# A change to a kernel

A Trainium2 kernel in raw Bass. Each change is traced through the code before it is run; then its result is given, and at the end why.

## The inputs

From the reference program:

~~~python
D_MODEL = 1024
BATCH = 1
SEQ = 1024
DEPTH = 2
DEC_BATCH = 8
DEC_SEQ = 4
PAST_LEN = 512
PAGE_SIZE = 128
N_MIXERS = 2
N_ATTN_LAYERS = (DEPTH + 1) // 2
N_CONV_LAYERS = DEPTH // 2
N_HEADS = 16
HEAD_DIM = D_MODEL // N_HEADS
N_KV_HEADS = 4
ROT_DIM = HEAD_DIM // 4
ROPE_THETA = 500000.0
IDX_HEADS = 8
IDX_DIM = 64
TOPK_MAX = 256
Q_BLOCK = 128
CONV_WIDTH = 3
D_FF = -(-8 * D_MODEL // (3 * 256)) * 256
EPS = 1e-6
Q_COLS = N_HEADS * HEAD_DIM
KV_COLS = N_KV_HEADS * HEAD_DIM
IQ_COLS = IDX_HEADS * IDX_DIM
ATTN_IN = Q_COLS + 2 * KV_COLS + IQ_COLS + IDX_DIM + IDX_HEADS
kernel_name = "dsa_shortconv_adaln_hybrid_step"
_drawn_inputs = setup_inputs
def setup_inputs(seed: int = 0) -> dict:
    key = jax.random.key(seed)
    ks = jax.random.split(key, 24)
    n_pages = PAST_LEN // PAGE_SIZE
    n_phys = (5 * DEC_BATCH * n_pages + 3) // 4
    def nrm(k, shape, scale=1.0):
        return scale * jax.random.normal(k, shape, jnp.float32)
    page_table = jax.random.permutation(ks[8], n_phys)[:DEC_BATCH * n_pages]
    page_table = page_table.reshape(DEC_BATCH, n_pages).astype(jnp.int32)
    return {
        "x_prompt": nrm(ks[0], (BATCH, SEQ, D_MODEL)),
        "x_sample": nrm(ks[1], (DEC_BATCH, DEC_SEQ, D_MODEL)),
        "c_prompt": nrm(ks[2], (BATCH, D_MODEL)),
        "c_sample": nrm(ks[3], (DEC_BATCH, D_MODEL)),
        "cache_k": nrm(ks[4], (N_ATTN_LAYERS, n_phys, PAGE_SIZE, N_KV_HEADS, HEAD_DIM)),
        "cache_v": nrm(ks[5], (N_ATTN_LAYERS, n_phys, PAGE_SIZE, N_KV_HEADS, HEAD_DIM)),
        "cache_kidx": nrm(ks[6], (N_ATTN_LAYERS, n_phys, PAGE_SIZE, IDX_DIM)),
        "state_conv": nrm(ks[7], (N_CONV_LAYERS, DEC_BATCH, CONV_WIDTH - 1, D_MODEL)),
        "page_table": page_table,
        "ada_w": nrm(ks[9], (DEPTH, D_MODEL, 6 * D_MODEL), 0.5 * D_MODEL ** -0.5),
        "ada_b": nrm(ks[10], (DEPTH, 6 * D_MODEL), 0.02),
        "norm1_g": 1.0 + nrm(ks[11], (DEPTH, D_MODEL), 0.02),
        "norm2_g": 1.0 + nrm(ks[12], (DEPTH, D_MODEL), 0.02),
        "final_g": 1.0 + nrm(ks[13], (D_MODEL,), 0.02),
        "attn_w_in": nrm(ks[14], (N_ATTN_LAYERS, D_MODEL, ATTN_IN), D_MODEL ** -0.5),
        "attn_w_out": nrm(ks[15], (N_ATTN_LAYERS, Q_COLS, D_MODEL), Q_COLS ** -0.5),
        "conv_w_in": nrm(ks[16], (N_CONV_LAYERS, D_MODEL, 3 * D_MODEL), D_MODEL ** -0.5),
        "conv_k": nrm(ks[17], (N_CONV_LAYERS, CONV_WIDTH, D_MODEL), CONV_WIDTH ** -0.5),
        "conv_w_out": nrm(ks[18], (N_CONV_LAYERS, D_MODEL, D_MODEL), D_MODEL ** -0.5),
        "ffn_w_gu": nrm(ks[19], (DEPTH, D_MODEL, 2 * D_FF), D_MODEL ** -0.5),
        "ffn_w_down": nrm(ks[20], (DEPTH, D_FF, D_MODEL), D_FF ** -0.5),
    }
def setup_inputs(seed=0):
    import zlib
    import numpy as np
    out = dict(_drawn_inputs(seed))
    spreads = {}
    factors = {'norm2_g': 6.551, 'final_g': 2.712, 'state_conv': 2.874}
    for name, (base, spread) in spreads.items():
        noise = np.random.default_rng([zlib.crc32(name.encode()), seed]).standard_normal(out[name].shape)
        drawn = base * np.exp(spread * noise) if base else spread * noise
        out[name] = __import__('jax').numpy.asarray(drawn.astype(out[name].dtype))
    for name, factor in factors.items():
        out[name] = (out[name] * factor).astype(out[name].dtype)
    return out
~~~

## The kernel

This version passes the check below. Parts that the changes do not touch are left out, as marked.

~~~python
from contextlib import ExitStack
import concourse.bass as bass
from concourse import mybir
F32 = mybir.dt.float32
F32R = mybir.dt.float32r
BF16 = mybir.dt.bfloat16
I32 = mybir.dt.int32
ACT = mybir.ActivationFunctionType
ALU = mybir.AluOpType
AX_X = mybir.AxisListType.X
P = 128
D = 1024
KT = D // P
SEQ = 1024
NB = 8
DS = 4
NS = NB * DS
T = SEQ + NS
NCH = 3
CH = T // NCH
# ... lines 21 to 34 left out
WR = 4
# ... lines 36 to 40 left out
SEG = {}
# ... lines 42 to 45 left out
UP0 = {}
_at = 0
for _name, _n in (("proj", N_PROJ), ("ffn0", N_FFN), ("conv", N_CONV), ("ffn1", N_FFN)):
    UP0[_name] = _at
    _at += _n
MM0 = {"proj": 0, "ffn0": 54, "conv": 54 + 6 * FT, "ffn1": 54 + 6 * FT + 9 * KT}
IT0 = {"out": 0, "ffn0": 3 * KT, "conv": 3 * KT + 3 * FT, "ffn1": 6 * KT + 3 * FT}
CK0 = {"out": 0, "ffn0": KT // 2, "conv": KT // 2 + FT // 2, "ffn1": KT + FT // 2}
def program(nc, x_prompt, x_sample, c_prompt, c_sample, cache_k, cache_v, cache_kidx, state_conv, page_table,
            ada_w, ada_b, norm1_g, norm2_g, final_g, attn_w_in, attn_w_out, conv_w_in, conv_k, conv_w_out,
            ffn_w_gu, ffn_w_down, k_ident, k_rot, k_cos, k_sin, k_causal, k_causal_s, k_bitf, k_biti,
            k_rep_i, k_sel_i, k_head, k_rep_a,
            y_prompt, y_sample, k_prompt, v_prompt, ki_prompt, conv_prompt, k_sample, v_sample, ki_sample,
            conv_sample):
    y_scr = nc.dram_tensor("y_scratch", [P, KT, T], F32, kind="Internal").ap()
    q_scr = nc.dram_tensor("q_scratch", [P, 12, T], F32, kind="Internal").ap()
    with ExitStack() as ctx:
        def sem(name):
            return ctx.enter_context(nc.semaphore(name))
        def sb(name, shape, dt=F32):
            return ctx.enter_context(nc.sbuf_tensor(name, shape, dt))
        def layout(*specs):
            with ExitStack() as inner:
                return [inner.enter_context(nc.sbuf_tensor(n, s, d)) for n, s, d in specs]
        ident = sb("ident", [P, P])
        rotm = sb("rotm", [P, P])
        ones = sb("ones", [P, P])
        vc = sb("vc", [P, 168])
        vec_b = vc[:, 0:96]
        vec_g = sb("vec_g", [P, 64])
        cT = vc[:, 96:168]
        uc = vc[:, 0:144].rearrange("p (k c) -> p k c", k=KT)
        sT = sb("sT", [P, KT, 2 * NB])
        mod = sb("mod", [P, 96, 9])
        gsc = sb("gsc", [P, 4, KT, 9])
        wraw = sb("wraw", [P, WR, KT, P])
        uhi = sb("uhi", [P, WR, KT, P], F32R)
        ulo = sb("ulo", [P, WR, KT, P], F32R)
        (y, hhi, hlo, draw, dhi, dlo, ahi, alo, sg, af, ssum, rstd, tsm, ub) = layout(
            ("y", [P, KT, T], F32), ("hhi", [P, KT, T], F32R), ("hlo", [P, KT, T], F32R),
# ... lines 86 to 91 stand in the diff
            ("_1", [P, KT, T], F32), ("_2", [P, 2 * KT, T], F32), ("kT", [P, 2, T], F32), ("kw", [P, T], F32),
            ("v_tok", [P, 9, 256], F32), ("wi_tok", [P, 9, 8], F32), ("ropeC", [P, T], F32), ("ropeS", [P, T], F32),
            ("psg", [P, 2, CH], F32), ("paf", [P, 2, CH], F32), ("pss", [P, CH], F32), ("prs", [P, CH], F32),
            ("qc_r", [P, 2, CH], F32), ("qst", [P, 3, CH], F32))
        (qiT, s_all, oT, Pb, PT, o_tok, cm, qcur, _3, _4, _5, _6, kiB, junk, qstage, s_smp, bv) = layout(
            ("qiT", [P, 4, T], F32), ("s_all", [P, 4224], F32), ("oT", [P, KT, T], F32), ("Pb", [P, 4, SEQ], F32),
            ("PT", [P, 2, SEQ], F32), ("o_tok", [P, D], F32), ("cm", [P, SEQ], F32), ("qcur", [P, 2, P], F32),
            ("_3", [P, 2, T], F32), ("_4", [P, T], F32), ("_5", [P, 9, 256], F32), ("_6", [P, 9, 8], F32),
            ("kiB", [P, T], F32), ("junk", [P, 4224 + LS], BF16), ("qstage", [P, KT, P], F32),
            ("s_smp", [P, LS], F32), ("bv", [P, 256], F32))
        (_7, relu, _8, Kr, Vr, xr, KTs, kxT, Ps, PTs, relS, qiS, qS, repa, repi, selis, vnew, qSr) = layout(
            ("_7", [P, KT, T], F32), ("relu", [P, 2, SEQ], F32), ("_8", [P, KT * T - 2 * SEQ], F32),
            ("Kr", [P, NPG, 256], F32), ("Vr", [P, NPG, 256], F32), ("xr", [P, NPG, 64], F32),
            ("KTs", [P, 2, LS], F32), ("kxT", [P, LS], F32), ("Ps", [P, LS], F32), ("PTs", [P, 5, P], F32),
            ("relS", [P, LS], F32), ("qiS", [64, NB, 8, DS], F32), ("qS", [P, KT, NS], F32),
            ("repa", [NS, P], F32), ("repi", [NS, 2, P], F32), ("selis", [P, 2, NS], F32), ("vnew", [DS, 256], F32),
            ("qSr", [P, 2, NB, 4 * DS], F32))
        pb = [ctx.enter_context(nc.psum_tensor(f"bank{i}", [P, 512], F32)) for i in range(0)]
        PS = ctx.enter_context(nc.psum_tensor("PS", [P, 8, 512], F32))
        bank = [PS[:, i, :] for i in range(8)]
# ... lines 112 to 117 stand in the diff
        w_loaded = [sem(f"w_loaded{i}") for i in range(WR)]
        wq_loaded = [sem(f"wq_loaded{i}") for i in range(WR)]
        d_loaded = [sem(f"d_loaded{i}") for i in range(2)]
        ada_mm, ada_read, gsc_rdy = sem("ada_mm"), sem("ada_read"), sem("gsc_rdy")
        up_hi, up_lo, up_mm = sem("up_hi"), sem("up_lo"), sem("up_mm")
        dn_hi, dn_lo, dn_mm, y_upd, y_tmp = sem("dn_hi"), sem("dn_lo"), sem("dn_mm"), sem("y_upd"), sem("y_tmp")
        silu_rdy, act_f, act_hi, act_lo = sem("silu_rdy"), sem("act_f"), sem("act_hi"), sem("act_lo")
        n_sq, n_add, n_stat, n_ms, n_rt, n_rs = (sem(f"n_{x}") for x in ("sq", "add", "stat", "ms", "rt", "rs"))
        n_t, n_sm, n_h, n_hi, n_lo = (sem(f"n_{x}") for x in ("t", "sm", "h", "hi", "lo"))
        rq_rdy, rot_mm, ts_rdy, qc_rdy, fin_rdy = (sem(x) for x in ("rq_rdy", "rot_mm", "ts_rdy", "qc_rdy", "fin_rdy"))
        q_stored = [sem(f"q_stored{i}") for i in range(3)]
        v_rdy, wi_row, tok_mm, tok_rdy, wi_rdy = (sem(x) for x in ("v_rdy", "wi_row", "tok_mm", "tok_rdy", "wi_rdy"))
        kv_stored = [sem(f"kv_stored{i}") for i in range(2)]
        vs_stored = sem("vs_stored")
        out_stored = sem("out_stored")
        x_part = [sem(f"x_part{i}") for i in range(5)]
        xa_evac, qi_loaded, kib_rdy = sem("xa_evac"), sem("qi_loaded"), sem("kib_rdy")
        ada_stg, ada_turn, mod_rdy = sem("ada_stg"), sem("ada_turn"), sem("mod_rdy")
        att_loaded, page_loaded = sem("att_loaded"), sem("page_loaded")
        qs_rdy, wir_mm, wir_rdy = sem("qs_rdy"), sem("wir_mm"), sem("wir_rdy")
        qsr_rdy = sem("qsr_rdy")
        kx_loaded, kx_mm, kx_rdy, sdot_mm, sdot_rdy, ssc_mm = (sem(x) for x in (
            "kx_loaded", "kx_mm", "kx_rdy", "sdot_mm", "sdot_rdy", "ssc_mm"))
        dot_mm, relu_rdy, score_rdy, sel = sem("dot_mm"), sem("relu_rdy"), sem("score_rdy"), sem("sel")
        mask_s_rdy, mask_rdy = sem("mask_s_rdy"), sem("mask_rdy")
        ks_loaded, vs_loaded, vn_loaded, rep_loaded, qs_loaded = (sem(x) for x in (
            "ks_loaded", "vs_loaded", "vn_loaded", "rep_loaded", "qs_loaded"))
        kst_mm, kst_rdy, ksn_rdy, ss_mm, ss_max, ss_neg, ss_exp, st_mm, st_ev, sv_mm, so_inv, so_rdy, sot_mm, sot_rdy = (
            sem(x) for x in ("kst_mm", "kst_rdy", "ksn_rdy", "ss_mm", "ss_max", "ss_neg", "ss_exp", "st_mm", "st_ev",
                             "sv_mm", "so_inv", "so_rdy", "sot_mm", "sot_rdy"))
        q_loaded, qcur_rdy, s_mm, p_max, p_neg, p_exp, tpa_mm, tpb_mm, eva, evb, pv_mm, r_inv, o_rdy = (
            sem(x) for x in ("q_loaded", "qcur_rdy", "s_mm", "p_max", "p_neg", "p_exp", "tpa_mm", "tpb_mm", "eva",
                             "evb", "pv_mm", "r_inv", "o_rdy"))
        ot_mm, ota, otb = sem("ot_mm"), sem("ota"), sem("otb")
        cv, cu_rdy, fin_mm, fin_ev, co_mm, co_ev = (sem(x) for x in ("cv", "cu_rdy", "fin_mm", "fin_ev", "co_mm", "co_ev"))
        fin_eva = sem("fin_eva")
        def after(eng, s, v):
            if not isinstance(v, int) or v > 0:
                eng.wait_ge(s, v)
        def chunk(n):
            return slice(CH * n, CH * (n + 1))
        def load_w(sp, seg, k, src, per=0, it=None, cols=P, free=None):
            n = SEG[seg] + k
            if free is not None:
                after(sp, *free)
            sp.dma_start(wraw[:, n % WR, :, 0:cols], src).then_inc(w_loaded[n % WR], 16)
        def raw_count(seg, k, per=0, it=None):
            n = SEG[seg] + k
            c = 16 * (n // WR + 1)
            return (n % WR, c if it is None else it * (4 * per) + c)
        def split_hi(act, seg, k, mm_free, per=0, it=None, cols=P):
            u = UP0[seg] + k
            slot, cnt = raw_count(seg, k, per, it)
            act.wait_ge(w_loaded[slot], cnt)
            if seg == "proj" and k < 8:
                act.wait_ge(wq_loaded[slot], 16 * (k // WR + 1))
            after(act, up_mm, mm_free)
            act.activation(uhi[:, u % WR, :, 0:cols], wraw[:, slot, :, 0:cols], ACT.Copy).then_inc(up_hi, 1)
        def split_lo(pool, seg, k, per=0, it=None, cols=P):
            u = UP0[seg] + k
            slot = (SEG[seg] + k) % WR
            after(pool, up_hi, u + 1 if it is None else it * per + u + 1)
            pool.tensor_tensor(ulo[:, u % WR, :, 0:cols], wraw[:, slot, :, 0:cols],
                               uhi[:, u % WR, :, 0:cols].bitcast(F32), ALU.subtract).then_inc(up_lo, 1)
        def product(pe, out, whi, wlo, xhi, xlo, count):
            n = 0
            for kt in range(count):
                for w, x in ((whi, xhi), (whi, xlo), (wlo, xhi)):
                    last = pe.matmul(out, w(kt), x(kt), start=(n == 0), stop=(n == 3 * count - 1))
                    n += 1
            return last
        def up_product(pe, out, slot, n, cols=P):
            return product(pe, out, lambda kt: uhi[:, slot, kt, 0:cols], lambda kt: ulo[:, slot, kt, 0:cols],
                           lambda kt: hhi[:, kt, chunk(n)], lambda kt: hlo[:, kt, chunk(n)], KT)
        def ada_src(m, it=None, per=0):
            return m
        def grp(g, i):
            return g if i is None else i * 2 + g
# ... lines 196 to 219 stand in the diff
            act.activation(mod[:, bass.ds(at, 4), :], bank[5][:, 0:36].rearrange("p (m c) -> p m c", m=4), ACT.Copy)\
                .then_inc(ada_read, 1)
        def dve_bias(dve, m0, m1, groups, count):
            dve.wait_ge(ada_read, groups)
            dve.tensor_tensor(mod[:, m0:m1, :], mod[:, m0:m1, :],
                              vec_b[:, m0:m1].unsqueeze(2).to_broadcast([P, m1 - m0, 9]), ALU.add).then_inc(mod_rdy, 1)
            dve.wait_ge(mod_rdy, count)
        def part(layer, which, ft=None):
            m = 48 * layer + 8 * which
            return mod[:, m:m + 8, :] if ft is None else mod[:, m + ft, :]
        NORM_SG = {0: (psg, paf, pss, prs)}
        def nbufs(q):
            return NORM_SG.get(q, (sg, af, ssum, rstd))
        def act_squares(act, q, n, ft, ready):
            b = nbufs(q)[0]
            k = (3 * q + n) * KT + ft
            ready(act, n, ft)
            after(act, n_add, k - 1)
            act.activation(b[:, k % 2, :], y[:, ft, chunk(n)], ACT.Square).then_inc(n_sq, 1)
        def dve_add(dve, q, n, ft):
            b, _, s, _ = nbufs(q)
            k = (3 * q + n) * KT + ft
            dve.wait_ge(n_sq, k + 1)
            if ft == 0:
                after(dve, n_stat, 3 * q + n)
                dve.tensor_copy(s[:], b[:, k % 2, :]).then_inc(n_add, 1)
            else:
                dve.wait_ge(n_add, k)
                dve.tensor_tensor(s[:], s[:], b[:, k % 2, :], ALU.add).then_inc(n_add, 1)
        def pe_stat(pe, q, n):
            pe.wait_ge(n_add, (3 * q + n + 1) * KT)
            after(pe, n_ms, 3 * q + n)
            pe.matmul(bank[4][:, 0:CH], ones[:], nbufs(q)[2][:], start=True, stop=True).then_inc(n_stat, 1)
        def dve_ms(dve, q, n):
            r = nbufs(q)[3]
            dve.wait_ge(n_stat, 3 * q + n + 1)
            after(dve, n_t, (3 * q + n) * KT)
            dve.tensor_scalar(r[:], bank[4][:, 0:CH], 1.0 / D, EPS, ALU.mult, ALU.add).then_inc(n_ms, 1)
        def act_root(act, q, n):
            r = nbufs(q)[3]
# ... lines 260 to 267 left out
        def dve_norm(dve, q, n, ft):
# ... lines 269 to 276 left out
            if n == 2 and q < 4:
# ... lines 278 to 281 left out
                g = gsc[:, q, ft, 1:9].unsqueeze(2).to_broadcast([P, NB, DS])
                sh = part(lay, pt, ft)[:, 1:9].unsqueeze(2).to_broadcast([P, NB, DS])
# ... lines 284 to 286 left out
        def act_norm(act, q, n, ft):
# ... lines 288 to 297 left out
            act.activation(hhi[:, ft, chunk(n)], a[:, k % 2, :], ACT.Copy).then_inc(n_hi, 1)
# ... lines 299 to 310 left out
        def act_split_d(act, c):
            for b in range(2):
                act.wait_ge(d_loaded[b], c * 16 + 16)
                after(act, dn_mm, c * 24)
                act.activation(dhi[:, b, :], draw[:, b, :], ACT.Copy).then_inc(dn_hi, 1)
# ... lines 316 to 320 left out
        def pe_down(pe, c, items, n, m0=0, m1=KT):
            for m in range(m0, m1):
# ... lines 323 to 328 left out
                product(pe, bank[6 + g % 2][:, 0:CH], lambda kt: dhi[:, kt, m * P:m * P + P],
                        lambda kt: dlo[:, kt, m * P:m * P + P], lambda kt: ahi[:, kt, chunk(n)],
                        lambda kt: alo[:, kt, chunk(n)], 2).then_inc(dn_mm, 1)
        def dve_down(dve, c, gate, n, m):
# ... lines 333 to 342 left out
            dve.tensor_tensor(tsm[:], b[:, PC:CH].rearrange("p (b t) -> p b t", t=DS),
                              gate(m)[:, 1:9].unsqueeze(2).to_broadcast([P, NB, DS]), ALU.mult).then_inc(y_tmp, 1)
            dve.wait_ge(y_tmp, c * 16 + (2 * m + 2))
            dve.tensor_tensor(y[:, m, SEQ:T], y[:, m, SEQ:T], tsm[:].rearrange("p b t -> p (b t)"), ALU.add)\
# ... lines 347 to 380 left out
            dve_ms(dve, q, 0)
            dve_recip(dve, q, 0)
            for m in range(KT):
                dve_down(dve, c, gate, 2, m)
                dve_add(dve, q, 1, m)
                dve_norm(dve, q, 0, m)
            dve_ms(dve, q, 1)
            dve_recip(dve, q, 1)
            for m in range(KT):
                dve_add(dve, q, 2, m)
                dve_norm(dve, q, 1, m)
            dve_ms(dve, q, 2)
            dve_recip(dve, q, 2)
            for m in range(KT):
                dve_norm(dve, q, 2, m)
        def act_final(act, n, ft):
            k = (12 + n) * KT + ft
            act.wait_ge(n_t, k + 1)
            act.activation(y[:, ft, chunk(n)], af[:, k % 2, :], ACT.Copy, scale=vec_g[:, 32 + ft:33 + ft])\
                .then_inc(n_h, 1)
        def sp_start(sp):
            sp.dma_start(ident[:], k_ident).then_inc(const_loaded, 16)
            sp.dma_start(vst[0:96, 0, :], ada_b.rearrange("l (m p) -> (l m) p", p=P)).then_inc(vec_loaded, 16)
            sp.dma_start(vst[0:16, 1, :], norm1_g.rearrange("l (m p) -> (l m) p", p=P)).then_inc(vec_loaded, 16)
            sp.dma_start(vst[16:32, 1, :], norm2_g.rearrange("l (m p) -> (l m) p", p=P)).then_inc(vec_loaded, 16)
            sp.dma_start(vst[32:40, 1, :], final_g.rearrange("(m p) -> m p", p=P)).then_inc(vec_loaded, 16)
            sp.dma_start(vst[40:64, 1, :], conv_k.rearrange("l j (m p) -> (l j m) p", p=P)).then_inc(vec_loaded, 16)
            sp.dma_start(vst[0:8, 2, :], c_prompt.rearrange("b (m p) -> (b m) p", p=P)).then_inc(vec_loaded, 16)
            sp.dma_start(vst[8:72, 2, :], c_sample.rearrange("b (m p) -> (b m) p", p=P)).then_inc(vec_loaded, 16)
            sp.dma_start(stst[0:2 * NB, :], state_conv.rearrange("l b c d -> (l b c) d")).then_inc(vec_loaded, 16)
            xp = x_prompt.rearrange("o (t p) d -> p (o t) d", p=P)
            for i in range(4):
                sp.dma_start(xst[:, 2 * i:2 * i + 2, :], xp[:, 2 * i:2 * i + 2, :]).then_inc(x_part[i], 16)
            sp.dma_start(xst[0:NS, 8, :], x_sample.rearrange("b t d -> (b t) d")).then_inc(x_part[4], 16)
            for k in range(ADA0):
                load_w(sp, "ada0", k, ada_block(k), free=(ada_mm, k - WR + 1))
            sp.dma_start(rotm[:], k_rot).then_inc(const_loaded, 16)
            sp.wait_ge(x_evac, 9)
            sp.wait_ge(xa_evac, 8)
            sp.dma_start(ropeC[:], k_cos).then_inc(const_loaded, 16)
# ... lines 421 to 427 stand in the diff
            pe.transpose(bank[0][:, 0:96], vst[0:96, 0, :], ident[0:96, 0:96])
            pe.transpose(bank[0][:, 96:160], vst[0:64, 1, :], ident[0:64, 0:64])
            pe.transpose(bank[6][:, 0:72], vst[0:72, 2, :], ident[0:72, 0:72]).then_inc(vec_mm, 1)
            for kt in range(KT):
                last = pe.transpose(bank[1][:, 16 * kt:16 * kt + 16], stst[0:2 * NB, kt * P:kt * P + P], ident[0:16, 0:16])
            last.then_inc(vec_mm, 1)
            for tt in range(9):
                w = P if tt < 8 else NS
                if tt == 8:
                    pe.wait_ge(x_part[4], 16)
                elif tt % 2 == 0:
                    pe.wait_ge(x_part[tt // 2], 16)
                after(pe, x_evac, tt - 1)
                after(pe, xa_evac, tt - 1)
                for kt in range(KT):
                    b = bank[2 + 2 * (tt % 2) + (kt // 4 if tt < 8 else 0)]
                    c = (kt % 4) * P if tt < 8 else kt * NS
                    last = pe.transpose(b[:, c:c + w], xst[0:w, tt, kt * P:kt * P + P], ident[0:w, 0:w])
# ... lines 446 to 451 stand in the diff
            dve.tensor_copy(vec_g[:], bank[0][:, 96:160])
            dve.tensor_copy(sT[:].rearrange("p k c -> p (k c)"), bank[1][:, 0:P]).then_inc(vec_rdy, 1)
            for tt in range(9):
                dve.wait_ge(xt_mm, 2 * tt + (1 if tt < 8 else 2))
                b = bank[2 + 2 * (tt % 2)]
                if tt < 8:
                    dve.tensor_copy(y[:, 0:4, tt * P:tt * P + P], b.rearrange("p (k t) -> p k t", k=4)).then_inc(x_evac, 1)
                else:
                    dve.tensor_copy(y[:, :, SEQ:T], b[:, 0:KT * NS].rearrange("p (k t) -> p k t", k=KT)).then_inc(x_evac, 1)
        def act_start(act):
            act.wait_ge(vec_mm, 1)
            act.activation(cT, bank[6][:, 0:72], ACT.Silu).then_inc(c_rdy, 1)
            for tt in range(8):
                act.wait_ge(xt_mm, 2 * tt + 2)
                act.activation(y[:, 4:8, tt * P:tt * P + P], bank[3 + 2 * (tt % 2)].rearrange("p (k t) -> p k t", k=4),
                               ACT.Copy).then_inc(xa_evac, 1)
        def x_there(eng, n, ft):
            if n == 0 and ft == 0:
                eng.wait_ge(x_evac, 9)
                eng.wait_ge(xa_evac, 8)
        def dve_gsc(dve, q):
            g0 = (0, 16, 8, 24)[q]
            lay, pt = sh_sc(q)
            dve.scalar_tensor_tensor(out=gsc[:, q], in0=part(lay, pt + 1), scalar=1.0,
                                     in1=vec_g[:, g0:g0 + 8].unsqueeze(2).to_broadcast([P, KT, 9]),
                                     op0=ALU.add, op1=ALU.mult).then_inc(gsc_rdy, 1)
        w_in = attn_w_in[0].rearrange("(c p) n -> p c n", p=P)
        def proj_src(t):
            if t < 8:
                return w_in[:, :, 0:D].rearrange("p c (a g r d) -> p c a g r d", a=2, g=2, r=4)[:, :, t // 4, :, t % 4, :]
            col = 1536 + (t - 8) * P if t < 12 else D + (t - 12) * P if t < 16 else 2048
            return w_in[:, :, col:col + (P if t < 16 else 72)]
        def sp_proj(sp):
            for t in range(N_PROJ):
                if t < WR:
                    load_wq(sp, t, (ada_mm, ADA0 - WR + t + 1))
                elif t < 8:
                    load_wq(sp, t, (up_lo, t - WR + 1))
                else:
                    if t >= WR + 4:
# ... lines 492 to 517 left out
        def load_wq(sp, t, free):
            n = SEG["proj"] + t
            after(sp, *free)
            sp.dma_start(wraw[:, n % WR, :, 0:64], proj_src(t)[:, :, 0, :]).then_inc(w_loaded[n % WR], 16)
            sp.dma_start(wraw[:, n % WR, :, 64:P], proj_src(t)[:, :, 1, :]).then_inc(wq_loaded[n % WR], 16)
# ... lines 523 to 532 left out
        def pe_proj(pe):
# ... lines 534 to 546 left out
            for tt in range(9):
# ... lines 548 to 550 left out
                tok = slice(tt * P, tt * P + w)
                product(pe, bank[m % 3][0:w, 0:256].rearrange("p (s n) -> p s n", s=2),
                        lambda kt: hhi[:, kt, tok], lambda kt: hlo[:, kt, tok],
                        lambda kt: uhi[:, 2:4, kt, :], lambda kt: ulo[:, 2:4, kt, :], KT).then_inc(up_mm, 1)
# ... lines 555 to 566 left out
            for tt in range(9):
# ... lines 568 to 572 left out
                for a in range(2):
                    pe.transpose(b[0:w, a * P:a * P + P], kT[:, a, tt * P:tt * P + w], ident[:])
                pe.transpose(b[0:w, 256:328], kw[0:72, tt * P:tt * P + w], ident[0:72, 0:72]).then_inc(tok_mm, 1)
        def act_proj(act):
            for t in range(4):
                split_hi(act, "proj", t, 0)
            for t in list(range(14)) + [16]:
                rows = P if t < 14 else 72
                for n in range(NCH):
# ... lines 582 to 587 left out
                    act.activation(psg[0:rows, r % 2, :], bank[m % 3][0:rows, 0:CH], ACT.Copy).then_inc(rq_rdy, 1)
# ... lines 589 to 608 left out
            rows = P if t < 14 else 64
            dve.wait_ge(rot_mm, r + 1)
            after(dve, fin_rdy, r - 1)
            dve.tensor_tensor(paf[0:rows, r % 2, :], bank[5 + r % 2][0:rows, 0:CH], ropeS[0:rows, chunk(n)], ALU.mult)\
                .then_inc(ts_rdy, 1)
            dve.wait_ge(qc_rdy, r + 1)
            dve.wait_ge(ts_rdy, r + 1)
            if t < 12:
                after(dve, q_stored[n], 16 * t)
                out = qst[:, n, :]
            else:
                out = kT[:, t - 12, chunk(n)] if t < 14 else kw[0:64, chunk(n)]
            dve.tensor_tensor(out, qc_r[0:rows, r % 2, :], paf[0:rows, r % 2, :], ALU.add).then_inc(fin_rdy, 1)
            if t == 14:
                dve.tensor_copy(kw[64:72, chunk(n)], psg[64:72, r % 2, :]).then_inc(wi_row, 1)
        def pool_proj(pool):
            for t in range(4):
                split_lo(pool, "proj", t)
            for t in range(15):
                rows = P if t < 14 else 64
                for n in range(NCH):
                    r = 3 * t + n
                    pool.wait_ge(rq_rdy, r + 1)
                    after(pool, fin_rdy, r - 1)
                    pool.tensor_tensor(qc_r[0:rows, r % 2, :], psg[0:rows, r % 2, :], ropeC[0:rows, chunk(n)], ALU.mult)\
                        .then_inc(qc_rdy, 1)
                if t + WR < N_PROJ:
                    split_lo(pool, "proj", t + WR, cols=P if t + WR < 16 else 72)
        def pe_norm0(pe):
            pe.wait_ge(c_rdy, 1)
            pe_stat(pe, 0, 0)
            for g in range(ADA0 // 4):
                pe_ada(pe, "ada0", g)
                if g:
                    pe_ada_turn(pe, g - 1, start_stage)
            pe_ada_turn(pe, ADA0 // 4 - 1, start_stage)
            pe_stat(pe, 0, 1)
            pe_stat(pe, 0, 2)
        def act_norm0(act):
            for ft in range(KT):
# ... lines 649 to 654 stand in the diff
                    act_ada_take(act, g - 1)
            act_ada_take(act, ADA0 // 4 - 1)
            act.wait_ge(gsc_rdy, 1)
            for n in range(2):
                for ft in range(KT):
                    act_squares(act, 0, n + 1, ft, x_there)
                    act_norm(act, 0, n, ft)
                act_root(act, 0, n + 1)
            for ft in range(KT):
                act_norm(act, 0, 2, ft)
        def dve_norm0(dve):
            for ft in range(KT):
                dve_add(dve, 0, 0, ft)
            dve_ms(dve, 0, 0)
            dve_recip(dve, 0, 0)
            dve.wait_ge(vec_rdy, 1)
            dve_bias(dve, 0, ADA0, ADA0 // 4, 1)
            dve_gsc(dve, 0)
            dve.wait_ge(gsc_rdy, 1)
            for n in range(NCH):
                for ft in range(KT):
                    if n < 2:
                        dve_add(dve, 0, n + 1, ft)
                    dve_norm(dve, 0, n, ft)
                if n < 2:
                    dve_ms(dve, 0, n + 1)
                    dve_recip(dve, 0, n + 1)
        def pool_norm_all(pool, q):
            for n in range(NCH):
                for ft in range(KT):
                    pool_norm(pool, q, n, ft)
        G0, G1 = ADA0 // 4, (ADA0 + ADA1) // 4
        def sp_ada1(sp):
            for k in range(WR):
                load_w(sp, "ada1", k, ada_block(ADA0 + k), free=(up_lo, N_PROJ - WR + k + 1))
            for k0, m0, cnt in ((WR, ADA0 + WR, 28), (WR + 28, 48, 48)):
                w = ada_w[m0 // 48].rearrange("(c p) n -> p c n", p=P)
                with sp.Fori(0, cnt // 4) as i:
                    for b in range(4):
                        sp.wait_ge(ada_mm, i * 4 + (ADA0 + k0 - WR + b + 1))
                        sp.dma_start(wraw[:, (SEG["ada1"] + k0 + b) % WR],
# ... lines 696 to 702 stand in the diff
                    pe_ada(pe, "ada1", g + 1, i)
                    pe_ada_turn(pe, g, stage, i)
            pe_ada(pe, "ada1", G1 - 1)
            pe_ada_turn(pe, G1 - 2, stage)
# ... lines 707 to 713 stand in the diff
                    act_ada_stage(act, g + 1, stage, i)
                    act_ada_take(act, g, i)
            act_ada_stage(act, G1 - 1, stage)
            act_ada_take(act, G1 - 2)
            act_ada_take(act, G1 - 1)
        def dve_gains(dve):
            dve_bias(dve, ADA0, ADA0 + ADA1, G1, 2)
            for q in range(1, 4):
                dve_gsc(dve, q)
            dve.wait_ge(gsc_rdy, 4)
        TILES = list(range(2, 8))
        L_OF = {i: P * (i + 1) for i in range(8)}
        S_AT = {}
        at = 0
        for i in TILES:
            S_AT[i] = at
            at += L_OF[i]
        def causal(i):
            return cm[:, SEQ - P - P * i:SEQ - P - P * i + L_OF[i]]
        def score(i):
            return s_all[:, S_AT[i]:S_AT[i] + L_OF[i]]
        bvi = bv[:].bitcast(I32)
        MX, NG, SM, RI = 0, 4, 8, 12
        BITF, BITI, WIR, HM, BS = 32, 64, 100, 104, 192
        def sp_att(sp):
            sp.wait_ge(fin_rdy, 45)
            sp.wait_ge(tok_rdy, 9)
            for b in range(2):
                sp.wait_ge(kv_stored[b], 32 * (5 - b))
            sp.wait_ge(up_mm, 54)
            sp.dma_start(bv[:, BITF:BITF + 32], k_bitf).then_inc(att_loaded, 16)
            sp.dma_start(bvi[:, BITI:BITI + 33], k_biti).then_inc(att_loaded, 16)
            sp.dma_start(bv[:, HM:HM + 8], k_head).then_inc(att_loaded, 16)
            sp.dma_start(bvi[0:1, 152:184], page_table.rearrange("(o b) n -> o (b n)", o=1)).then_inc(page_loaded, 16)
            sp.dma_start(cm[:], k_causal).then_inc(att_loaded, 16)
            sp.dma_start(repi[:], k_rep_i).then_inc(att_loaded, 16)
            sp.dma_start(selis[:], k_sel_i).then_inc(att_loaded, 16)
            sp.dma_start(s_smp[0:NS, :], k_causal_s).then_inc(att_loaded, 16)
            sp.dma_start(qS[:], q_scr[:, 0:8, SEQ:T]).then_inc(qs_loaded, 16)
            sp.wait_ge(page_loaded, 16)
            for b in range(NB):
# ... lines 755 to 761 left out
            for b in range(NB):
# ... lines 763 to 775 left out
            for i in range(8):
                if i:
                    sp.wait_ge(qcur_rdy, 8 * i)
                else:
                    sp.wait_ge(ada_turn, G1)
                sp.dma_start(qstage[:], q_scr[:, 0:8, P * i:P * i + P]).then_inc(q_loaded, 16)
        def pe_index_s(pe):
# ... lines 783 to 788 left out
            for b in range(NB):
# ... lines 790 to 792 left out
                for n in range(NPG):
                    last = pe.transpose(bank[4][0:64, n * P:n * P + P], xr[:, n, :], ident[:])
# ... lines 795 to 802 left out
                if j == 3:
                    pe.wait_ge(sdot_rdy, g + 1)
                    for c in (slice(0, PAST), slice(PAST, LS)):
                        last = pe.matmul(wide(2)[0:NS, c], selis[:, g, :], relS[:, c], start=(g == 0), stop=(g == 1))
                    last.then_inc(ssc_mm, 1)
        def dve_index_s(dve):
# ... lines 809 to 812 left out
            q = qiT[:, :, SEQ:T].rearrange("p j (b t) -> p j b t", t=DS)
# ... lines 814 to 821 left out
            for b in range(NB):
# ... lines 823 to 835 left out
        def cols(L):
            return [slice(c, min(c + 512, L)) for c in range(0, L, 512)]
# ... lines 838 to 876 left out
        def dve_select(dve, entries, first):
# ... lines 878 to 880 left out
            cnt, ge, kk, sig, th, cand, inc = range(7)
# ... lines 882 to 884 left out
            def count(j, threshold):
                s, rows, L, _ = entries[j]
                at = threshold if isinstance(threshold, float) else one(cand, j)[0:rows]
                return dve.tensor_scalar(junk[0:rows, offs[j]:offs[j] + L], s, at, 0.0, ALU.is_ge, ALU.add,
                                         accum_out=one(cnt, j)[0:rows])
# ... lines 890 to 893 left out
            for j, (s, rows, L, k) in enumerate(entries):
                ins = dve.tensor_scalar(one(ge, j), one(cnt, j), float(k), None, ALU.is_ge)
# ... lines 896 to 910 left out
            def small(step, g, i):
                a, b = groups[g]
                if step == 1:
                    signal(dve.tensor_tensor(v(ge, a, b), v(cnt, a, b), v(kk, a, b), ALU.is_ge))
# ... lines 915 to 948 left out
            for j, (s, rows, L, k) in reversed(list(enumerate(entries))):
                c = slice(0, L)
                A, B = relu[0:rows, 0, c], relu[0:rows, 1, c]
                t = one(cand, j)[0:rows]
                n = one(cnt, j)[0:rows]
# ... lines 954 to 963 left out
        def pe_att_s(pe):
            pe.wait_ge(mask_rdy, 1)
            pe.wait_ge(qsr_rdy, 1)
            for b in range(NB):
                pe.wait_ge(ks_loaded, 80 * (b + 1))
                after(pe, kst_rdy, 2 * b)
                for a in range(2):
                    for n in range(NPG):
                        last = pe.transpose(bank[4 + a][:, n * P:n * P + P], Kr[:, n, a * P:a * P + P], ident[:])
                last.then_inc(kst_mm, 1)
                pe.wait_ge(kst_rdy, 2 * b + 2)
                for c in (slice(0, PAST), slice(PAST, LS)):
# ... lines 976 to 983 left out
                for n in range(NPG):
                    pe.transpose(bank[2][:, n * P:n * P + P], Ps[:, n * P:n * P + P], ident[:])
                pe.transpose(bank[3][0:DS, 0:P], Ps[:, PAST:LS], ident[:]).then_inc(st_mm, 1)
# ... lines 987 to 996 left out
                pe.transpose(bank[7][0:64, 0:P], Ps[:, 0:64], ident[:]).then_inc(sot_mm, 1)
                pe.wait_ge(sot_rdy, 2 * b + 2)
        def dve_att_s(dve):
# ... lines 1000 to 1004 left out
            for b in range(NB):
# ... lines 1006 to 1028 left out
        def act_att_s(act):
            for b in range(NB):
# ... lines 1031 to 1052 left out
        def pe_turn(pe, i, hh, r):
# ... lines 1054 to 1058 left out
            for j in range(i + 1):
                last = pe.transpose(bank[4 + j // 4][:, (j % 4) * P:(j % 4) * P + P], Pb[:, hh, j * P:j * P + P], ident[:])
# ... lines 1061 to 1076 left out
        def pe_att(pe):
            for i in range(8):
# ... lines 1079 to 1093 left out
                for ft in range(KT):
                    last = pe.transpose(bank[4 + ft // 4][:, (ft % 4) * P:(ft % 4) * P + P],
                                        o_tok[:, ft * P:ft * P + P], ident[:])
# ... lines 1097 to 1117 left out
        def dve_out(dve, i, hh, r):
# ... lines 1119 to 1126 left out
            o = o_tok[:, 0:D].rearrange("p (x r d) -> p x r d", x=4, r=4)[:, hh]
# ... lines 1128 to 1156 left out
        def act_turned(act, i, hh, r):
# ... lines 1158 to 1161 left out
            act.activation(PT[:, hh % 2, 0:w], bank[4][:, 0:w], ACT.Copy).then_inc(eva, 1)
        def act_att(act):
            for i in range(8):
# ... lines 1165 to 1174 left out
                act.activation(oT[:, 0:4, P * i:P * i + P], bank[4].rearrange("p (k t) -> p k t", k=4), ACT.Copy)\
                    .then_inc(ota, 1)
        def pool_att(pool):
            for i in range(8):
                pool.wait_ge(q_loaded, 16 * (i + 1))
                for a in range(2):
                    after(pool, s_mm, 16 * i - 2 + 2 * a)
                    pool.tensor_copy(qcur[:, a, :], qstage[:, 4 * a, :]).then_inc(qcur_rdy, 1)
                with pool.Fori(1, 4) as r:
                    for a in range(2):
                        pool.wait_ge(s_mm, r * 4 + (16 * i - 2 + 2 * a))
                        pool.tensor_copy(qcur[:, a, :], qstage[:, bass.ds(r + 4 * a, 1), :].rearrange("p o t -> p (o t)"))\
# ... lines 1187 to 1193 left out
        def sp_out(sp):
            for k in range(WR):
                load_w(sp, "ffn0", k, gu_src(0, k), free=(ada_mm, 96 - WR + k + 1))
# ... lines 1197 to 1210 left out
        def act_out(act):
# ... lines 1212 to 1214 left out
            for lc in range(4):
                act_split_d(act, lc)
                after(act, dn_mm, 24 * lc)
                for jj in range(2):
                    for n in range(NCH):
                        act.activation(ahi[:, jj, chunk(n)], oT[:, 2 * lc + jj, chunk(n)], ACT.Copy).then_inc(act_hi, 1)
# ... lines 1221 to 1246 left out
        def sp_ffn(sp, name, layer):
# ... lines 1248 to 1250 left out
            with sp.Fori(0, FT // 2 - 1) as i:
                for k in range(4):
                    n = SEG[name] + 4 + k
                    sp.wait_ge(up_lo, i * 4 + (u0 + k + 1))
                    sp.dma_start(wraw[:, n % WR], gu_src(layer, 4 + k, i)).then_inc(w_loaded[n % WR], 16)
# ... lines 1256 to 1289 left out
        def act_ffn_item(act, name, jj, n, lc=0, i=None):
# ... lines 1291 to 1297 left out
            act.activation(ahi[:, jj, chunk(n)], af[:, p, :], ACT.Copy).then_inc(act_hi, 1)
# ... lines 1299 to 1362 left out
        def conv_src(k):
            ft, b = divmod(k, 3)
            col = (1, 2, 0)[b] * D + ft * P
# ... lines 1366 to 1401 left out
        def act_conv(act):
            for ft in range(KT):
                for n in range(NCH):
# ... lines 1405 to 1409 left out
                    act.activation(sg[:, p, :], bank[2 * p][:, 0:CH], ACT.Copy).then_inc(silu_rdy, 1)
                    act.wait_ge(act_f, f + 1)
                    act.activation(ahi[:, ft % 2, chunk(n)], af[:, p, :], ACT.Copy).then_inc(act_hi, 1)
# ... lines 1413 to 1486 left out
        def pe_end(pe):
            pe.wait_ge(n_add, 15 * KT)
            pe_stat(pe, 4, 2)
            for tt in range(9):
# ... lines 1491 to 1494 left out
                for kt in range(KT):
                    b = bank[2 * (tt % 2) + kt // 4]
                    last = pe.transpose(b[0:w, (kt % 4) * P:(kt % 4) * P + P], y[:, kt, tt * P:tt * P + w], ident[:])
                    if kt % 4 == 3:
# ... lines 1499 to 1501 left out
            for kt in range(KT):
                last = pe.transpose(bank[2 + kt // 4][0:18, (kt % 4) * P:(kt % 4) * P + P], uc[:, kt, :], ident[:])
            last.then_inc(co_mm, 1)
        def dve_end(dve):
            for tt in range(9):
                w = P if tt < 8 else NS
                dve.wait_ge(fin_mm, 2 * tt + 1)
                dve.tensor_copy(xst[0:w, tt, 0:512], bank[2 * (tt % 2)][0:w, :]).then_inc(fin_ev, 1)
            dve.wait_ge(co_mm, 1)
            dve.tensor_copy(stst[0:18, 0:512], bank[2][0:18, :]).then_inc(co_ev, 1)
            dve.tensor_copy(stst[0:18, 512:D], bank[3][0:18, :]).then_inc(co_ev, 1)
        def act_end(act):
            for tt in range(9):
                w = P if tt < 8 else NS
                act.wait_ge(fin_mm, 2 * tt + 2)
                act.activation(xst[0:w, tt, 512:D], bank[2 * (tt % 2) + 1][0:w, :], ACT.Copy).then_inc(fin_eva, 1)
        def sp_end(sp):
            yp = y_prompt.rearrange("o (t p) d -> p (o t) d", p=P)
            for tt in range(9):
# ... lines 1521 to 1523 left out
                sp.dma_start(dst, xst[0:P if tt < 8 else NS, tt, :]).then_inc(out_stored, 16)
            sp.wait_ge(co_ev, 2)
            sp.dma_start(conv_prompt.rearrange("l b c d -> (l b c) d"), stst[0:2, :]).then_inc(out_stored, 16)
            sp.dma_start(conv_sample.rearrange("l b c d -> (l b c) d"), stst[2:18, :]).then_inc(out_stored, 16)
# ... lines 1528 to 1602 left out
def _constants():
    import numpy as np
    pos = np.concatenate([np.arange(SEQ), np.tile(PAST + np.arange(DS), NB)]).astype(np.float32)
    inv = (np.float32(500000.0) ** (-np.arange(0, 16, 2, dtype=np.float32) / np.float32(16))).astype(np.float32)
    ang = (pos[:, None] * inv[None, :]).astype(np.float32)
    cos, sin = np.cos(ang).T, np.sin(ang).T
    C, S, R = np.ones((P, T), np.float32), np.zeros((P, T), np.float32), np.zeros((P, P), np.float32)
# ... lines 1610 to 1619 left out
    row = np.arange(P)
# ... lines 1621 to 1626 left out
    rep_a = np.zeros((NS, NB, P), np.float32)
    for b in range(NB):
# ... lines 1629 to 1637 left out
_OUTS = [(1, SEQ, D), (NB, DS, D), (1, 1, SEQ, 4, 64), (1, 1, SEQ, 4, 64), (1, 1, SEQ, 64), (1, 1, 2, D),
         (1, NB, DS, 4, 64), (1, NB, DS, 4, 64), (1, NB, DS, 64), (1, NB, 2, D)]
# ... lines 1640 to 1656 left out
~~~

## The check

Each version is built for the chip and then run in the instruction-level simulator with its race detector on. The run must end, and the outputs must be finite and agree with the reference within bounds. A version can fail by a data race, a semaphore race, a deadlock, NaN or inf, wrong values, a read of memory that it has not written, or a refusal by the build. The simulator fills memory that was never written with NaN and refuses most reads of bytes that still belong to an earlier tile.

## Change 1, to the kernel above

~~~diff
--- before.py
+++ after.py
@@ -86,6 +86,7 @@
             ("draw", [P, 2, D], F32), ("dhi", [P, 2, D], F32R), ("dlo", [P, 2, D], F32R),
             ("ahi", [P, 2, T], F32R), ("alo", [P, 2, T], F32R), ("sg", [P, 2, CH], F32), ("af", [P, 2, CH], F32),
             ("ssum", [P, CH], F32), ("rstd", [P, CH], F32), ("tsm", [P, NB, DS], F32), ("ub", [P, 2 + SEQ + NB * 6], F32))
+        (_9, stg) = layout(("_9", [P, 37856], F32), ("stg", [P, 2, P], F32))
         (_0, xst, vst, stst) = layout(("_0", [P, KT, T], F32), ("xst", [P, 9, D], F32), ("vst", [P, 3, P], F32),
                                   ("stst", [2 * NB + 2, D], F32))
         (_1, _2, kT, kw, v_tok, wi_tok, ropeC, ropeS, psg, paf, pss, prs, qc_r, qst) = layout(
@@ -112,6 +113,7 @@
         def wide(i):
             return PS[:, i:i + 2, :].rearrange("p b n -> p (b n)")
         vec_loaded, x_loaded, const_loaded = sem("vec_loaded"), sem("x_loaded"), sem("const_loaded")
+        stg_zero = sem("stg_zero")
         vec_mm, vec_rdy, c_rdy = sem("vec_mm"), sem("vec_rdy"), sem("c_rdy")
         xt_mm, x_evac = sem("xt_mm"), sem("x_evac")
         y_spilled, y_back = sem("y_spilled"), sem("y_back")
@@ -196,24 +198,28 @@
         def pe_ada(pe, seg, g, i=None):
             k = 4 * g if seg == "ada0" else 4 * g - ADA0
             after(pe, ada_stg, grp(g - 1, i))
-            for b in range(4):
-                slot, cnt = raw_count(seg, k + b, 8, i)
-                pe.wait_ge(w_loaded[slot], cnt)
-                for kt in range(KT):
-                    last = pe.matmul(bank[6 + g % 2][0:9, P * b:P * b + P], cT[:, kt:72:KT], wraw[:, slot, kt, :],
+            for kt in range(KT):
+                for b in range(4):
+                    slot, cnt = raw_count(seg, k + b, 8, i)
+                    if kt == 0:
+                        pe.wait_ge(w_loaded[slot], cnt)
+                    last = pe.matmul(bank[6 + g % 2][32 * b:32 * b + 9, 0:P], cT[:, kt:72:KT], wraw[:, slot, kt, :],
                                      start=(kt == 0), stop=(kt == KT - 1))
-                last.then_inc(ada_mm, 1)
+                    if kt == KT - 1:
+                        last.then_inc(ada_mm, 1)
         def pe_ada_turn(pe, g, stage, i=None):
             pe.wait_ge(ada_stg, grp(g + 1, i))
             after(pe, ada_read, grp(g, i))
-            for b in range(4):
-                last = pe.matmul(bank[5][:, 9 * b:9 * b + 9], stage[0:9, g % 2, P * b:P * b + P], ident[0:9, 0:9],
-                                 start=True, stop=True)
-            last.then_inc(ada_turn, 1)
+            pick = ident[:].rearrange("p (b x) -> p b x", x=32)[:, :, 0:9]
+            pe.matmul(bank[5][:, 0:36].rearrange("p (b c) -> p b c", c=9), stage[:, g % 2, :], pick,
+                      start=True, stop=True).then_inc(ada_turn, 1)
         def act_ada_stage(act, g, stage, i=None):
             act.wait_ge(ada_mm, 4 * g + 4 if i is None else i * 8 + (4 * g + 4))
             after(act, ada_turn, grp(g - 1, i))
-            act.activation(stage[0:9, g % 2, :], bank[6 + g % 2][0:9, :], ACT.Copy).then_inc(ada_stg, 1)
+            for b in range(4):
+                q = slice(32 * b, 32 * b + 9)
+                last = act.activation(stage[q, g % 2, :], bank[6 + g % 2][q, 0:P], ACT.Copy)
+            last.then_inc(ada_stg, 1)
         def act_ada_take(act, g, i=None):
             act.wait_ge(ada_turn, grp(g + 1, i))
             at = 4 * g if i is None else i * 8 + 4 * g
@@ -421,7 +427,7 @@
             sp.dma_start(ropeS[:], k_sin).then_inc(const_loaded, 16)
         def ada_block(m):
             return ada_w[m // 48].rearrange("(c p) n -> p c n", p=P)[:, :, (m % 48) * P:(m % 48 + 1) * P]
-        start_stage = stst[:].rearrange("p (a x) -> p a x", a=2)
+        start_stage = stg
         def pe_start(pe):
             pe.wait_ge(vec_loaded, 128)
             pe.wait_ge(const_loaded, 16)
@@ -446,6 +452,7 @@
                     if kt % 4 == 3:
                         last.then_inc(xt_mm, 1)
         def dve_start(dve):
+            dve.memset(stg[:], 0.0).then_inc(stg_zero, 1)
             dve.memset(ones[:], 1.0)
             dve.wait_ge(vec_mm, 2)
             dve.tensor_copy(vec_b, bank[0][:, 0:96])
@@ -649,6 +656,7 @@
                 act_squares(act, 0, 0, ft, x_there)
             act_root(act, 0, 0)
             act.wait_ge(vec_mm, 2)
+            act.wait_ge(stg_zero, 1)
             for g in range(ADA0 // 4):
                 act_ada_stage(act, g, start_stage)
                 if g:
@@ -696,7 +704,7 @@
                                      w[:, :, bass.ds(i * (4 * P) + ((m0 % 48) + b) * P, P)])\
                             .then_inc(w_loaded[(SEG["ada1"] + k0 + b) % WR], 16)
         def pe_ada1(pe):
-            stage = qstage[:].rearrange("p (a x) t -> p a (x t)", a=2)
+            stage = stg
             pe_ada(pe, "ada1", G0)
             with pe.Fori(0, (G1 - G0) // 2 - 1) as i:
                 for g in (G0, G0 + 1):
@@ -707,7 +715,7 @@
             pe_ada_turn(pe, G1 - 1, stage)
             pe.wait_ge(ada_read, G1)
         def act_ada1(act):
-            stage = qstage[:].rearrange("p (a x) t -> p a (x t)", a=2)
+            stage = stg
             act_ada_stage(act, G0, stage)
             with act.Fori(0, (G1 - G0) // 2 - 1) as i:
                 for g in (G0, G0 + 1):
~~~

### Trace

1. The hunks in order.
 - Layout: adds pad `_9` [P, 37856] and `stg` [P, 2, P] F32.
 - Semaphores: adds `stg_zero`.
 - `pe_ada`: loops swapped to kt outside b; output moves from `[0:9, P*b:P*b+P]` to `[32*b:32*b+9, 0:P]` of bank 6 + g%2.
 - `pe_ada_turn`: four matmuls become one, through `pick`, into bank 5 columns 0:36.
 - `act_ada_stage`: one copy becomes four, with one `ada_stg` increment on the last.
 - `start_stage` and both `stage` views (over `stst` and `qstage`) become `stg`.
 - `dve_start` gains the memset with `stg_zero`; `act_norm0` gains the wait on it.

2. Which bytes does `stg` share? T = 1056 and CH = 352. In the first layout, in fp32 elements: y, hhi, hlo end at 25344; draw, dhi, dlo at 31488; ahi, alo at 35712; sg, af at 37120; ssum, rstd at 37824; tsm at 37856; ub runs to 38930. `stg` is 37856..38112, so it lies exactly on the head of `ub` and starts where tsm ends.

3. The other layouts. The start layout ends at 8448 + 9216 + 384 + 1024 = 19072. The projection layout, through `qst`, ends at 36872. The attention layout, with LS = 516 (PAST plus DS), ends near 36120: junk of 4740 bf16 is 2370 words, qstage ends at 35344, s_smp at 35860, bv at 36120. The sample layout ends below 24000. None reaches 37856, so psg, qst, the rope tables, bv and qstage are all clear of `stg`. Byte 152448 of the area lies under the end of ub, so the space total does not grow.

4. Could `ub` be written while `stg` is live? Its name belongs to the convolution, whose lines are left out. DVE passes `dve_bias(dve, ADA0, ADA0 + ADA1, G1, 2)` and so `ada_read` = G1 before its gains, and ACT's take of the last group waits `ada_turn` = G1. The last PE read of `stg` is thus ahead of anything that depends on those gains, as the second layer does. No printed line touches `ub` earlier.

5. Product layout for g = 0: b = 0..3 write partitions 0..8, 32..40, 64..72 and 96..104 of bank 6, columns 0:128. Each b after the first gets `start` at kt = 0 while the groups of the earlier b are open in the same bank. Does one start erase another's sum? The Trainium skill's PSUM page says the cleared region is the bank times the 32-partition quadrants written, and that groups in different quadrants are independent. Each b has a quadrant of its own, so all eight kt terms add up. These are column tiles with full K = 128, not different row tiles of one tiling mode, which must not meet unordered in one bank quadrant.

6. Legality: the output starts are 0, 32, 64, 96 with 9 rows each, within one quadrant. The skill's tensor engine page permits those start partitions as the column tile. The stationary operand `cT[:, kt:72:KT]` is 9 columns starting at partition 0, as before. No printed line sets a tile position; the output start determines it.

7. Weight slots: a group needs four consecutive blocks at once, and WR = 4. PE waits all four `w_loaded` during kt = 0. Load k waits `(ada_mm, k - WR + 1)`; for k = 4..7 that is 1..4, all supplied by group 0, whose increments come on its last four matmuls. For g = 1, block 7 therefore waits only for group 0's total of 4, and nothing in group 1 waits on itself. In ada1 the first four loads need only `up_lo`; in the first Fori, trip 0 needs ADA0 + b + 1, supplied by the first ada1 group, and each further trip adds 4. The increment for b still follows the last read of that slot, so overwriting it is safe. No cycle appears.

8. Counts: four `ada_mm` per group are unchanged, so `4 * g + 4` means all four quadrants are complete. `ada_stg` and `ada_turn` remain one per group. For g = 2, PE waits `ada_stg` ≥ 1 before reusing bank 6, which is group 0 copied. In a steady Fori trip the offset `i * 2 + g` matches two groups per trip; the tail after the loop keeps its absolute numbers.

9. Does one increment cover four ACT copies? ScalarE's queue is strict FIFO by the skill, and an engine-attached update fires on its instruction's completion. The four copies are the same size and in order, so the last one's signal comes after the other three. They write disjoint rows and none reads another's output.

10. Bank sharing during staging: ACT reads bank 6 + g%2 at rows and columns just written, with no unwritten row read. PE meanwhile may write only the other parity bank or bank 5. Bank 6's earlier 72-column transpose is read by the Silu, and `pe_norm0` waits `c_rdy` first. Bank 5 is rewritten only after `ada_read` ≥ g.

11. The turn reads all 128 rows of `stage[:, g % 2, :]`, of which ACT writes 36. Are the other 92 NaN? `dve.memset(stg[:], 0.0)` covers both parities and all partitions. ACT waits `stg_zero` ≥ 1 before its first copy, and PE waits `ada_stg` after that, so the memset precedes both the ACT overwrite and the PE read. The memset itself waits for nothing and precedes every other use of those bytes.

12. Values: out[m, b, c] = Σk stage[k, m] · ident[k, 32b + c] = stage[32b + c, m], with zeros elsewhere contributing nothing. Column 9b + c of bank 5 is feature m of block b under condition c, exactly what `act_ada_take` reads with `m=4`. Shapes: lhsT 128×128, moving 4×9 with step 32 in ident, output 36 columns. A three-dimensional moving operand and output already appear in the v product. ident is loaded before `pe_start` passes `const_loaded`.

13. Joining the two phases in one buffer: group G0 writes parity G0%2 after `ada_turn` ≥ G0 − 1, so turn G0 − 2, the last reader of that half, is done. The zero rows need no second memset, as all copies hit the same row ranges. Freed waits: none was removed; `vec_mm` ≥ 2 in `act_norm0` stays, and the `qstage` load still waits `ada_turn` = G1.

14. Weighing: the riskiest new access is the full-height read of `stg`, closed by the memset together with `act.wait_ge(stg_zero, 1)`. Next is four open accumulations in one bank, closed by the quadrant scope of the start flag. What remains open is the build's handling of output start 96 and the unseen uses of `ub`. No printed line yields a fault, so the forecast is a pass.

Verdict before the run: it passes the check (chance of passing: 80 in 100).

### Result

The version passed the check. It also gave the right result on a Trainium2 chip.

## Why change 1 passed

A near version failed with a data race:

~~~text
PsumBankConflict: PSUM bank conflict (core 0): PE WRITE(PS) and the earlier PE WRITE(PS) both use PSUM bank 5, partitions 0-31, and nothing orders them: the earlier instruction is PE instruction #149 and engine PE is only synchronized with PE instructions through #116. PSUM collision: two Tensor Engine matmuls from different row tiles (stationary operands at SBUF partitions 0 and 32, tiling mode 32x128) write the same PSUM bank quadrant (partitions 0-127 and 0-127) without ordering. The PE array runs different row tiles of one tiling mode concurrently; on trn2 this is NRT error 1004 (PSUM_COLLISION) at 4 or more fp32 columns per matmul and silently wrong sums at 1-2 columns.
[cut]
~~~

From that version to this one (the hunks that bear on the fault; one other is left out):

~~~diff
--- before.py
+++ after.py
@@ -87,6 +87,7 @@
             ("ahi", [P, 2, T], F32R), ("alo", [P, 2, T], F32R), ("sg", [P, 2, CH], F32), ("af", [P, 2, CH], F32),
             ("ssum", [P, CH], F32), ("rstd", [P, CH], F32), ("tsm", [P, NB, DS], F32), ("ub", [P, 2 + SEQ + NB * 6], F32))
-        (_0, xst, vst, stst, stg) = layout(("_0", [P, KT, T], F32), ("xst", [P, 9, D], F32), ("vst", [P, 3, P], F32),
-                                  ("stst", [2 * NB + 2, D], F32), ("stg", [P, 2, P], F32))
+        (_9, stg) = layout(("_9", [P, 37856], F32), ("stg", [P, 2, P], F32))
+        (_0, xst, vst, stst) = layout(("_0", [P, KT, T], F32), ("xst", [P, 9, D], F32), ("vst", [P, 3, P], F32),
+                                  ("stst", [2 * NB + 2, D], F32))
         (_1, _2, kT, kw, v_tok, wi_tok, ropeC, ropeS, psg, paf, pss, prs, qc_r, qst) = layout(
             ("_1", [P, KT, T], F32), ("_2", [P, 2 * KT, T], F32), ("kT", [P, 2, T], F32), ("kw", [P, T], F32),
@@ -113,4 +114,5 @@
             return PS[:, i:i + 2, :].rearrange("p b n -> p (b n)")
         vec_loaded, x_loaded, const_loaded = sem("vec_loaded"), sem("x_loaded"), sem("const_loaded")
+        stg_zero = sem("stg_zero")
         vec_mm, vec_rdy, c_rdy = sem("vec_mm"), sem("vec_rdy"), sem("c_rdy")
         xt_mm, x_evac = sem("xt_mm"), sem("x_evac")
@@ -209,8 +211,7 @@
             pe.wait_ge(ada_stg, grp(g + 1, i))
             after(pe, ada_read, grp(g, i))
-            for b in range(4):
-                q = slice(32 * b, 32 * b + 9)
-                last = pe.matmul(bank[5][:, 9 * b:9 * b + 9], stage[q, g % 2, :], ident[q, q], start=True, stop=True)
-            last.then_inc(ada_turn, 1)
+            pick = ident[:].rearrange("p (b x) -> p b x", x=32)[:, :, 0:9]
+            pe.matmul(bank[5][:, 0:36].rearrange("p (b c) -> p b c", c=9), stage[:, g % 2, :], pick,
+                      start=True, stop=True).then_inc(ada_turn, 1)
         def act_ada_stage(act, g, stage, i=None):
             act.wait_ge(ada_mm, 4 * g + 4 if i is None else i * 8 + (4 * g + 4))
@@ -452,4 +453,5 @@
                         last.then_inc(xt_mm, 1)
         def dve_start(dve):
+            dve.memset(stg[:], 0.0).then_inc(stg_zero, 1)
             dve.memset(ones[:], 1.0)
             dve.wait_ge(vec_mm, 2)
@@ -655,4 +657,5 @@
             act_root(act, 0, 0)
             act.wait_ge(vec_mm, 2)
+            act.wait_ge(stg_zero, 1)
             for g in range(ADA0 // 4):
                 act_ada_stage(act, g, start_stage)
@@ -702,5 +705,5 @@
                             .then_inc(w_loaded[(SEG["ada1"] + k0 + b) % WR], 16)
         def pe_ada1(pe):
-            stage = qstage[:, 0:2, :]
+            stage = stg
             pe_ada(pe, "ada1", G0)
             with pe.Fori(0, (G1 - G0) // 2 - 1) as i:
@@ -713,5 +716,5 @@
             pe.wait_ge(ada_read, G1)
         def act_ada1(act):
-            stage = qstage[:, 0:2, :]
+            stage = stg
             act_ada_stage(act, G0, stage)
             with act.Fori(0, (G1 - G0) // 2 - 1) as i:
~~~

The change puts the four blocks of one group in partitions 0, 32, 64 and 96 of the stage. The turn is where that could break: it brings them together in bank 5, columns 0:36.

The near version looped over b with `stage[q, g % 2, :]` and `ident[q, q]`, q starting at 32·b. Its message names that pair: two PE writes to bank 5, stationary operands at partitions 0 and 32, mode 32x128, unordered. Rule: matmuls from different row tiles of one tiling mode must not write one bank quadrant unordered. It stands in the message and in the PSUM skill page. At 9 columns each, the message gives error 1004.

This version issues one matmul with `stage[:, g % 2, :]` against `pick`. K is 128, so there is no second row tile. It then reads all 128 rows, of which ACT writes 36. `dve.memset(stg[:], 0.0).then_inc(stg_zero, 1)` and `act.wait_ge(stg_zero, 1)` make the other 92 zero. A `stg` at element 37856, which overlaps only `ub`, instead of `qstage` in the ada1 phase, keeps them zero. What would happen without the memset is not run. In the kernel before the change, every turn matmul read `stage[0:9, ...]`, one row tile.

The trace in hindsight. Steps 11 and 12 decided it: zeroed rows plus one full-height matmul. The offsets recount: tsm ends at 37856, `ub` at 38930, `qst` at 36872, `bv` at 36120, and the sample layout at 23904. Step 5 raised row tiles only for the product; the trace never asked about them for the turn, where the near version failed. Step 4 leaned on left-out `ub` lines, and step 9 inferred completion order from strict FIFO. Step 14 left the build's handling of output start 96 open; the build, the simulator run and the right result on the chip settle that case.

To carry over. When matmul operands move to 32-aligned partition groups and their results meet in one PSUM bank, check whether the stationary operands start in different row tiles. If one full-height matmul replaces them, check who zeroes each row that it reads but no one else writes.
